# A change to a kernel

A Trainium2 kernel in raw Bass. Each change is traced through the code before it is run; then its result is given, and at the end why.

## The inputs

From the reference program:

~~~python
D_MODEL = 1024
BATCH = 1
SEQ = 1024
DEPTH = 1
ATTN_HEAD_DIM = 64
ATTN_HEADS_PER_GROUP = 4
ATTN_GROUPS = ((128, 1), (512, 4), (2048, 16))
N_ATTN_GROUPS = 3
ATTN_HEADS = ATTN_HEADS_PER_GROUP * N_ATTN_GROUPS
ATTN_WIDTH = ATTN_HEADS * ATTN_HEAD_DIM
ATTN_OUT_WIDTH = ATTN_HEADS_PER_GROUP * ATTN_HEAD_DIM
ATTN_BLOCK = 128
DN_HEADS = 4
DN_HEAD_DIM = 128
DN_WIDTH = DN_HEADS * DN_HEAD_DIM
DN_CONV = 4
DN_CHUNK = 64
D_FF = 2816
FFN_CONV = 3
NORM_EPS = 1e-6
IN_SIZES = (ATTN_WIDTH, ATTN_WIDTH, ATTN_WIDTH,
            3 * DN_WIDTH,
            DN_HEADS, DN_HEADS,
            DN_WIDTH,
            D_MODEL, D_MODEL)
IN_WIDTH = sum(IN_SIZES)
kernel_name = "hybrid_dilated_attn_gated_deltanet_convglu"
_drawn_inputs = setup_inputs
def setup_inputs(seed: int = 0) -> dict:
    key = jax.random.key(seed)
    ks = jax.random.split(key, 20)
    f32 = jnp.float32
    def nrm(k, shape, scale):
        return jax.random.normal(k, shape, f32) * scale
    dt = jnp.exp(jax.random.uniform(ks[5], (DEPTH, DN_HEADS), f32)
                 * (jnp.log(0.1) - jnp.log(0.001)) + jnp.log(0.001))
    return {
        "x": nrm(ks[0], (BATCH, SEQ, D_MODEL), 1.0),
        "norm1_w": 1.0 + nrm(ks[1], (DEPTH, D_MODEL), 0.02),
        "w_in": nrm(ks[2], (DEPTH, D_MODEL, IN_WIDTH), D_MODEL ** -0.5),
        "dn_conv_w": nrm(ks[3], (DEPTH, DN_CONV, 3 * DN_WIDTH), DN_CONV ** -0.5),
        "dn_a_log": jnp.log(jax.random.uniform(ks[4], (DEPTH, DN_HEADS), f32, 1.0, 16.0)),
        "dn_dt_bias": dt + jnp.log(-jnp.expm1(-dt)),
        "dn_onorm_w": 1.0 + nrm(ks[6], (DEPTH, DN_HEAD_DIM), 0.02),
        "w_pa": nrm(ks[7], (DEPTH, ATTN_OUT_WIDTH, D_MODEL), ATTN_OUT_WIDTH ** -0.5),
        "w_pb": nrm(ks[8], (DEPTH, DN_WIDTH, D_MODEL), DN_WIDTH ** -0.5),
        "w_o": nrm(ks[9], (DEPTH, D_MODEL, D_MODEL), D_MODEL ** -0.5),
        "norm2_w": 1.0 + nrm(ks[10], (DEPTH, D_MODEL), 0.02),
        "w_up": nrm(ks[11], (DEPTH, D_MODEL, 2 * D_FF), D_MODEL ** -0.5),
        "ffn_conv_w": nrm(ks[12], (DEPTH, FFN_CONV, 2 * D_FF), FFN_CONV ** -0.5),
        "ffn_conv_b": nrm(ks[13], (DEPTH, 2 * D_FF), 0.01),
        "w_down": nrm(ks[14], (DEPTH, D_FF, D_MODEL), D_FF ** -0.5),
        "final_norm_w": 1.0 + nrm(ks[15], (D_MODEL,), 0.02),
    }
def setup_inputs(seed=0):
    import zlib
    import numpy as np
    out = dict(_drawn_inputs(seed))
    spreads = {}
    factors = {'norm1_w': 4.433,
     'dn_onorm_w': 7.956,
     'norm2_w': 13.966,
     'ffn_conv_b': 27.247,
     'final_norm_w': 8.183}
    for name, (base, spread) in spreads.items():
        noise = np.random.default_rng([zlib.crc32(name.encode()), seed]).standard_normal(out[name].shape)
        drawn = base * np.exp(spread * noise) if base else spread * noise
        out[name] = __import__('jax').numpy.asarray(drawn.astype(out[name].dtype))
    for name, factor in factors.items():
        out[name] = (out[name] * factor).astype(out[name].dtype)
    return out
~~~

## The kernel

This version passes the check below. Parts that the changes do not touch are left out, as marked.

~~~python
from contextlib import ExitStack
import concourse.bass as bass
from concourse import mybir
F32 = mybir.dt.float32
F32R = mybir.dt.float32r
ALU = mybir.AluOpType
ACT = mybir.ActivationFunctionType
AX = mybir.AxisListType.X
P = 128
S = 1024
D = 1024
NT = S // P
KT = D // P
HALF = 512
EPS = 1e-6
# ... lines 16 to 24 left out
NH = 4
# ... lines 26 to 33 left out
FT = FF // P
# ... lines 35 to 40 left out
OL_AT, OH_AT, PRAW_AT, LAST_ROW_AT = 158880, 183456, 208288, 224672
# ... lines 42 to 51 left out
        for kind, col in (("q", COL_Q), ("k", COL_K), ("v", COL_V)):
# ... lines 53 to 71 left out
OFF_PE = ("nv", "load", "ml", "sv0", "sv1", "sv2", "ts", "tl", "ex")
# ... lines 73 to 75 left out
def mixer_schedule(jobs):
    dn = dn_stages()
    items = [("w", 0)]
    ready = []
    units = att_units()
    combine = {}
    free_slot = 0
# ... lines 83 to 88 stand in the diff
            if n and k == 2:
                pk, pt, _ = jobs[n - 1]
# ... lines 91 to 114 left out
            if n == len(jobs) - 1 and k == 4:
                items += [("gload", 0), ("gload", 1)]
            slot = n * KT + k
            if kind == "gate" and t == 0 and k == 0:
# ... lines 119 to 124 stand in the diff
                        start = (n + 1 + i // 2 * 2) * KT
                        combine.setdefault(start, []).append(("cmbA", i))
# ... lines 127 to 133 stand in the diff
                    items.append(("dn",) + dn.pop(0))
                while dn and dn[0][0] in OFF_PE:
                    items.append(("dn",) + dn.pop(0))
# ... lines 137 to 139 left out
def count(seq):
    return {key: n + 1 for n, key in enumerate(seq)}
def build(nc, x, norm1_w, w_in, dn_conv_w, dn_a_log, dn_dt_bias, dn_onorm_w, w_pa, w_pb, w_o,
# ... lines 143 to 145 left out
    w_in2, w_pa2, w_pb2, w_o2, w_up2, w_dn2 = w_in[0], w_pa[0], w_pb[0], w_o[0], w_up[0], w_down[0]
    conv_d = nc.dram_tensor("conv_d", [4 * NH, P, S], F32, kind="Internal").ap()
    og_d = nc.dram_tensor("og_d", [NG, S, AH * OC], F32, kind="Internal").ap()
    ob_d = nc.dram_tensor("ob_d", [NH, P, S], F32, kind="Internal").ap()
# ... lines 150 to 155 stand in the diff
        top.enter_context(nc.allow_non_contiguous_dma(reason="a few small parameter rows"))
        def sem(name):
            return top.enter_context(nc.semaphore(name))
        def psum(name, cols=HALF):
            return top.enter_context(nc.psum_tensor(name, [P, cols], F32))
        def sb(ctx, name, shape, dt=F32):
            return ctx.enter_context(nc.sbuf_tensor(name, shape, dt))
        acc = [psum("acc0", S), psum("acc1", S)]
        bank_ab = psum("bank_ab", S)
        bank_a, bank_b = bank_ab[:, 0:HALF], bank_ab[:, HALF:S]
        att_ps = psum("att_ps", S)
        every = [acc[0][:, 0:HALF], acc[0][:, HALF:S], acc[1][:, 0:HALF], acc[1][:, HALF:S],
                 bank_a[:, :], bank_b[:, :], att_ps[:, 0:HALF], att_ps[:, HALF:S]]
        ident = sb(top, "ident", [P, P])
        ones = sb(top, "ones", [P, P])
        prm = sb(top, "prm", [P, PT_COLS])
        small = sb(top, "small", [P, 32])
        xh_at = nc.sbuf_base
        xh = sb(top, "xh", [P, KT, S], F32R)
        xl_at = nc.sbuf_base
        xl = sb(top, "xl", [P, KT, S], F32R)
        ring = (sb(top, "w_raw", [P, 2, KT, P]), sb(top, "w_high", [P, 2, KT, P], F32R),
                sb(top, "w_low", [P, 2, KT, P], F32R))
# ... lines 179 to 181 left out
        ups = UpRoom(nc, sem, xh, xh_at, xl, xl_at, ring, u_ring[0], nc.sbuf_base)
        mixed, places, ready = mixer(nc, sem, sb, acc, bank_ab, att_ps, ident, ones, prm, small, xh, xl, xd,
              norm1_w, norm2_w, dn_conv_w, ffn_conv_w, ffn_conv_b, w_in2, dn_a_log, dn_dt_bias, dn_onorm_w, conv_d, og_d, ob_d, gate_d, m_d, t_d,
# ... lines 185 to 191 stand in the diff
        KB = 1024
        half = KT // 2
# ... lines 194 to 199 stand in the diff
        self.tiny_at = base + 48 * KB
        assert self.tiny_at + 32 <= ol_at
# ... lines 202 to 204 left out
        rows = [at("u_x03", [P, 4, KT, P], praw_at), at("u_x45", [P, 2, KT, P], oh_at + 8 * KB),
                at("u_x67", [P, 2, KT, P], ol_at + 8 * KB)]
        self.rows = [rows[0][:, st] for st in range(4)] + [rows[1 + j][:, st] for j in range(2) for st in range(2)]
        self.first_rows = [rows[0][:, 2 * j:2 * j + 2] for j in range(2)]
        self.second_rows = [rows[1][:], rows[2][:]]
        raw, wh, wl = ring
        self.raw_at = base - 3 * 8 * KB
        self.raw = [at("u_raw_even", [P, 2, KT, P], ol_at + 8 * KB), raw]
        sums_at = [oh_at + 20 * KB, oh_at + 22 * KB, last_row_at, last_row_at + 2 * KB]
        self.sums = [at(f"u_s{n + 1}", [P, half, P], sums_at[n]) for n in range(4)]
        self.low_room = [at(f"f_w_low{n}", [P, HALF], sums_at[n], F32R) for n in range(4)]
# ... lines 216 to 220 left out
        self.cv = at("u_conv", [P, 2, S], oh_at + 8 * KB)
        self.gh2 = at("f_gh", [P, 2, S], praw_at, F32R)
        self.gl2 = at("f_gl", [P, 2, S], praw_at + 8 * KB, F32R)
# ... lines 224 to 230 stand in the diff
        def t(n):
            return self.th[n][:], self.tl[n][:]
        b00, b10, b11 = block(lo, slice(0, HALF)), block(hi, slice(0, HALF)), block(hi, slice(HALF, S))
        self.moving = [b00, t(2), t(3), t(1), b10, b11, t(4)]
        self.s_full, self.s_high, self.s_low = sem("u_t_full"), sem("u_t_high"), sem("u_t_low")
        self.s_raw = s_raw
        self.s_sum, self.s_vhi, self.s_vlo = sem("u_sums"), sem("u_own_high"), sem("u_own_low")
        self.s_acc = sem("u_acc_done")
    def source(self, t, q):
        raw, half = self.raw[t % 2], KT // 2
        return [raw[:, 0, 0:half], self.sums[1][:], self.sums[2][:], self.sums[0][:], raw[:, 0, half:KT],
                self.sums[3][:], raw[:, 1, half:KT]][q]
    def load(self, sp, t, w_up2):
        for j in range(2):
            load_columns(sp, self.raw[t % 2][:, j], w_up2[:, t * P + j * FF:(t + 1) * P + j * FF], self.s_raw[t % 2])
# ... lines 246 to 248 left out
        raw, half = self.raw[t % 2], KT // 2
# ... lines 250 to 267 left out
        summed = {1: 2, 2: 3, 3: 1, 5: 4}
# ... lines 269 to 285 left out
    ss, ms, rstd, mhalf = small[:, 0:8], small[:, 8:16], small[:, 16:24], small[:, 24:32]
    raw, wh, wl = ring
# ... lines 288 to 292 left out
    s_sq, s_ms, s_rstd, s_xn = sem("n_squares"), sem("n_mean_square"), sem("n_rstd"), sem("n_scaled")
    s_tr, s_hi, s_lo, s_prm, s_prt = (sem("n_transposed"), sem("n_high"), sem("n_low"),
                                      sem("n_params_ready"), sem("n_params_transposed"))
    rows = 2 * FT
# ... lines 297 to 322 left out
        def square(i):
            act.wait_ge(s_x[i], 16)
            if i:
                act.wait_ge(s_sq, i)
            nc.scalar.activation(junk, xs[i], ACT.Square, accum_out=ss[:, i:i + 1]).then_inc(s_sq, 1)
# ... lines 328 to 356 left out
        def mean_square(i):
            dve.wait_ge(s_sq, i + 1)
            nc.vector.tensor_scalar(ms[:, i:i + 1], ss[:, i:i + 1], 1.0 / D, EPS, ALU.mult,
                                    ALU.add).then_inc(s_ms, 1)
# ... lines 361 to 445 left out
    items = mixer_schedule(jobs)
# ... lines 447 to 451 left out
    dn = [it[1:] for it in items if it[0] == "dn" and it[1] not in OFF_PE]
# ... lines 453 to 470 left out
    raw, wh, wl = ring
# ... lines 472 to 474 left out
    s_acc, s_taken = sem("m_acc_done"), sem("m_acc_taken")
# ... lines 476 to 494 left out
    s_gst = [sem("m_gate_stored0"), sem("m_gate_stored1")]
# ... lines 496 to 599 left out
        def slot(h):
            return 2 * (h % 2) + h // 2
# ... lines 602 to 1309 left out
    mixed = (x_sync, x_scalar, x_gpsimd, x_vector, x_tensor)
    assert (ol_at, oh_at, praw_at, rows_at[-1]) == (OL_AT, OH_AT, PRAW_AT, LAST_ROW_AT)
    places = (rows_at, y_at, praw_at, gates, oh, ol)
    ready = (s_taken, s_attk, att_no[("cmbT", NT - 1)], s_obl, len(ob_no), s_gst, s_co, s_gate)
    return mixed, places, ready
def merge_and_project(nc, sem, acc, every, ident, small, prm, xh, xl, w_pa2, w_pb2, w_o2, places, ready,
                      gate_d, xd, h_d, w_up2, ring, g_ring, u_ring, ups):
    ss, ms, rstd, mhalf = small[:, 0:8], small[:, 8:16], small[:, 16:24], small[:, 24:32]
# ... lines 1318 to 1322 left out
    raw, wh, wl = ring
# ... lines 1324 to 1327 left out
    s_y1, s_t, s_y2, s_yh, s_yl = (sem("g_first_term"), sem("g_second_term"), sem("g_y_ready"), sem("g_y_high"),
                                   sem("g_y_low"))
    s_praw = [sem(f"p_w_loaded{j}") for j in range(KT // PAIR)]
    s_phi, s_plo, s_x = sem("p_w_high"), sem("p_w_low"), sem("p_x_loaded")
    s_k, s_bank, s_mm, s_h = sem("p_k_done"), sem("p_bank_done"), sem("p_product"), sem("p_h_added")
    s_sq, s_ms, s_rstd, s_xn = sem("p_squares"), sem("p_mean_square"), sem("p_rstd"), sem("p_scaled")
# ... lines 1334 to 1342 left out
    xn, junk = [gates[:, 0, 0, :], gates[:, 1, 1, :]], gates[:, 0, 1, :]
    xf = ups.rows
    t2 = [[every[6], every[7]], [every[0], every[1]], [every[2], every[3]], [every[0], every[1]],
          [every[2], every[3]], [every[0], every[1]], [every[4], every[5]], [every[6], every[7]]]
    acc_a, acc_b = acc[1], acc[0]
    def slot(m):
        return (NJ + m) % 2
    def m_sync(sp):
        def load(m):
            sp.wait_ge(s_wlo, m - 1)
            load_branch_columns(sp, raw[:, slot(m)], m, w_pa2, w_pb2, s_raw[slot(m)])
            sp.wait_ge(x_gst[m % 2], 16 * ((KT + m) // 2 + 1))
            sp.wait_ge(s_y2, m - 1)
            sp.dma_start(gates[:, m % 2], gate_d.rearrange("(j m) p c -> m p j c", j=2)[m]
                         ).then_inc(s_gate[m % 2], 16)
# ... lines 1358 to 1372 left out
        for st in range(NT):
# ... lines 1374 to 1379 left out
        for st in range(NT):
# ... lines 1381 to 1386 left out
        def split(m):
            act.wait_ge(s_raw[slot(m)], 32 * (m // 2 + 1))
            act.wait_ge(s_pb, m - 1)
            nc.scalar.activation(wh[:, slot(m), 0:NW], raw[:, slot(m), 0:NW], ACT.Copy).then_inc(s_whi, 1)
# ... lines 1391 to 1414 left out
        for st in range(NT + 1):
# ... lines 1416 to 1452 left out
        for st in range(NT + 1):
# ... lines 1454 to 1484 left out
        def add(half, st):
            cols = slice(half * HALF, (half + 1) * HALF)
            nc.vector.tensor_tensor(h[st][:, cols], h[st][:, cols], every[st], ALU.add).then_inc(s_h, 1)
# ... lines 1488 to 1494 left out
        for st in range(NT):
            dve.wait_ge(s_bank, st + 1)
            add(0, st)
        for st in range(NT):
# ... lines 1499 to 1510 left out
        half = KT // 2
        def by_tile(n, j):
            return ups.tf[n][:].rearrange("p k (s c) -> p s k c", c=P)[:, 2 * j:2 * j + 2]
        def combine(n, first, second):
            for j in range(2):
                nc.vector.tensor_tensor(by_tile(n, j), first(j), second(j), ALU.subtract).then_inc(ups.s_full, 1)
# ... lines 1517 to 1589 left out
        for st in range(NT):
# ... lines 1591 to 1604 left out
    def first_half(pe, j):
        pe.wait_ge(u_wlo, j + 1)
        if j == 0:
            pe.wait_ge(s_lo, NT // 2)
        for k in range(KT):
# ... lines 1610 to 1616 stand in the diff
    s_acc = ups.s_acc
    s_prod, s_one, s_mix = sem("u_product_done"), sem("u_first_copied"), sem("u_mixed")
# ... lines 1619 to 1681 stand in the diff
        @block.sync
        def _(sp):
            x_sync(sp)
            m_sync(sp)
# ... lines 1686 to 1702 stand in the diff
            for t in range(1, FT):
# ... lines 1704 to 1733 stand in the diff
            x_scalar(act)
            m_scalar(act)
            def tap0(t, j):
                if t == 0:
                    act.wait_ge(s_acc, j + 1)
                    act.wait_ge(ups.s_full, 8)
                else:
                    act.wait_ge(s_mix, NP * t if j else NP * t - 1)
                    act.wait_ge(s_glu, t)
                w = PT_FFN + (FCONV - 1) * 2 * FT + j * FT + t
                b = PT_BIAS + j * FT + t
                nc.scalar.activation(cv[:, j, :], banks(t)[j][:], ACT.Identity, bias=prm[:, b:b + 1],
                                     scale=prm[:, w:w + 1]).then_inc(s_tap0, 1)
            def silu(t):
                act.wait_ge(s_taken, 2 * t + 1)
                nc.scalar.activation(cv[:, 0, :], cv[:, 0, :], ACT.Silu).then_inc(s_silu, 1)
# ... lines 1750 to 1785 stand in the diff
                tap0(t - 1, 1)
# ... lines 1787 to 1792 left out
                silu(t - 1)
                for q in range(1, 6):
# ... lines 1795 to 1816 stand in the diff
            x_gpsimd(pool)
            m_gpsimd(pool)
            for t in range(1, FT):
# ... lines 1820 to 1822 left out
                if t < LAST:
# ... lines 1824 to 1839 stand in the diff
                                        ALU.pow).then_inc(s_rstd, 1)
        @block.vector
        def _(dve):
            x_vector(dve)
            m_vector(dve)
            def taps(t, j):
                dve.wait_ge(s_tap0, 2 * t + 1 + j)
                for tap in (1, 2):
                    w = PT_FFN + (FCONV - 1 - tap) * 2 * FT + j * FT + t
                    ins = nc.vector.scalar_tensor_tensor(cv[:, j, tap:S], banks(t)[j][:, 0:S - tap], prm[:, w:w + 1],
                                                         cv[:, j, tap:S], ALU.mult, ALU.add)
                    if tap == 1:
                        ins.then_inc(s_tap, 1)
                        dve.wait_ge(s_tap, 2 * t + 1 + j)
                    else:
                        ins.then_inc(s_taken, 1)
            def gated(t):
                dve.wait_ge(s_taken, 2 * t + 2)
                dve.wait_ge(s_silu, t + 1)
                if t:
                    dve.wait_ge(s_gst, 16 * t)
                nc.vector.tensor_tensor(ups.glu, halves(cv[:, 0, :]), halves(cv[:, 1, :]), ALU.mult).then_inc(s_glu, 1)
            def mix(t, n):
                gate, value = banks(t)
                a, b, d, x = gate[:, 0:HALF], gate[:, HALF:S], value[:, 0:HALF], value[:, HALF:S]
                dve.wait_ge(s_prod, NP * (t - 1) + (2, 3, 4, 4, 5, 6, 7)[n])
                if n == 0:
                    dve.wait_ge(s_one, t)
                if n not in (0, 4):
                    dve.wait_ge(s_mix, NP * (t - 1) + {1: 1, 2: 1, 3: 2, 5: 3, 6: 2}[n])
# ... lines 1870 to 1892 stand in the diff
                taps(t - 1, 0)
                if t == 1:
                    mix(t, 0)
                taps(t - 1, 1)
# ... lines 1897 to 1928 stand in the diff
            x_tensor(pe)
            m_tensor(pe)
            def whole_turn():
                for j in range(2):
                    pe.wait_ge(s_wlo, j + 1)
                    for k in range(KT):
                        mm = product3(nc, acc[j], wh[:, j, k, :], wl[:, j, k, :], xh[:, k, :], xl[:, k, :],
                                      HALVES[1:2], k == 0, k == KT - 1)
                    mm.then_inc(s_acc, 1)
            def turn(t):
                gate, value = banks(t)
                a, b, d, x = gate[:, 0:HALF], gate[:, HALF:S], value[:, 0:HALF], value[:, HALF:S]
                for q, to in enumerate((a, d, b, x, a, b, d)):
# ... lines 1942 to 1948 left out
                    if q == 4:
                        pe.wait_ge(s_one, t)
                    if q == 5:
                        pe.wait_ge(s_mix, NP * (t - 1) + 2)
                    if q == 6:
                        pe.wait_ge(s_mix, NP * (t - 1) + 1)
                    high, low = ups.moving[q]
                    for k in range(KT // 2):
                        for j, (w, x) in enumerate(((ups.vh[q], high), (ups.vh[q], low), (ups.vl[q], high))):
# ... lines 1958 to 2001 stand in the diff
        "norm2_w", "w_up", "ffn_conv_w", "ffn_conv_b", "w_down", "final_norm_w"]
def kernel(**inputs):
# ... lines 2004 to 2009 left out
    for name in _INS:
        a = _np.ascontiguousarray(inputs[name])
        arrays[f"in_{name}_dram"] = a
        args.append(nc.dram_tensor(f"in_{name}_dram", a.shape, _mybir.dt.from_np(a.dtype), kind="ExternalInput").ap())
    for i, (shape, dtype) in enumerate(_OUTS):
        dt = _mybir.dt.from_np(_np.dtype(dtype))
        args.append(nc.dram_tensor(f"out_{i}_dram", shape, dt, kind="ExternalOutput").ap())
# ... lines 2017 to 2019 left out
~~~

## The check

Each version is built for the chip and then run in the instruction-level simulator with its race detector on. The run must end, and the outputs must be finite and agree with the reference within bounds. A version can fail by a data race, a semaphore race, a deadlock, NaN or inf, wrong values, a read of memory that it has not written, or a refusal by the build. The simulator fills memory that was never written with NaN and refuses most reads of bytes that still belong to an earlier tile.

## Change 1, to the kernel above

~~~diff
--- before.py
+++ after.py
@@ -83,6 +83,8 @@
     GAP = {"a_qk": 3, "a_pT": 2, "a_pv": 1}
     for n, (kind, t, _) in enumerate(jobs):
         for k in range(KT):
+            beside = bool(ready)
+            placed = False
             items.append(("mm", n, k))
             if k == 0:
                 items.append(("w", n + 1))
@@ -119,6 +121,7 @@
                 free_slot = max(free_slot, slot + 3)
             if slot >= free_slot and ready:
                 items.append(ready.pop(0))
+                placed = True
                 free_slot = slot + GAP[items[-1][0]]
                 if items[-1] == ("a_pv", units[-1]):
                     for i in range(NT):
@@ -127,7 +130,7 @@
                         combine[start + (9 if i % 2 else 4)] = [("cmb", i)]
                         combine[start + (12 if i % 2 else 7)] = [("cmbT", i)]
             items += combine.pop(slot, [])
-            if n > 1 + 3 * NH and dn and k % 2 == 1:
+            if n > 1 + 3 * NH and dn and (placed if beside else k % 2 == 1):
                 if dn[0][0] == "rest":
                     dn.pop(0)
                 else:
@@ -150,6 +153,7 @@
     gate_d = nc.dram_tensor("gate_d", [2 * KT, P, S], F32, kind="Internal").ap()
     h_d = nc.dram_tensor("h_d", [S, D], F32, kind="Internal").ap()
     glu_d = nc.dram_tensor("glu_d", [FT, P, S], F32, kind="Internal").ap()
+    gsum_d = nc.dram_tensor("gsum_d", [FT, P, HALF], F32, kind="Internal").ap()
     m_d = nc.dram_tensor("m_d", [NT, NBLK, NH, BASE, BASE], F32, kind="Internal").ap()
     t_d = nc.dram_tensor("t_d", [NT, NBLK, NH, 2, BASE, BASE], F32, kind="Internal").ap()
     with ExitStack() as top:
@@ -185,7 +189,7 @@
               w_pa2, w_pb2, ring, m_ring, g_ring)
         merged, merged_banks = merge_and_project(nc, sem, acc, every, ident, small, prm, xh, xl, w_pa2, w_pb2, w_o2, places, ready,
                                    gate_d, xd, h_d, w_up2, ring, g_ring, u_ring, ups)
-        ffn(nc, sem, sb, mixed, merged, merged_banks, acc, bank_ab, att_ps, every, prm, small, xh, xl, w_up2, w_dn2, h_d, glu_d, final_norm_w,
+        ffn(nc, sem, sb, mixed, merged, merged_banks, acc, bank_ab, att_ps, every, prm, small, xh, xl, w_up2, w_dn2, h_d, glu_d, gsum_d, final_norm_w,
             outd, ring, u_ring, xl_at, ups)
 class UpRoom:
     def __init__(self, nc, sem, xh, xh_at, xl, xl_at, ring, s_raw, base):
@@ -194,6 +198,7 @@
         def at(name, shape, offset, dt=F32):
             return nc.alloc_sbuf_tensor_at(name, shape, dt, offset=offset)
         self.t_at = base
+        self.xh_at = xh_at
         places = {1: (base, base + 8 * KB), 2: (base + 16 * KB, base + 24 * KB), 4: (base + 32 * KB, base + 40 * KB)}
         ol_at, oh_at, praw_at, last_row_at = OL_AT, OH_AT, PRAW_AT, LAST_ROW_AT
         places[3] = (ol_at, ol_at + 16 * KB)
@@ -224,7 +229,8 @@
         free_low = at("u_free_low", [P, 4, S], xl_at)
         free_high = at("u_free_high", [P, 4, S], xh_at)
         self.one, self.two, self.three, self.four = (free_low[:, k, HALF:S] for k in range(4))
-        self.glu, self.first_glu = free_high[:, 0:2, HALF:S], free_high[:, 2:4, HALF:S]
+        self.glu = free_high[:, 0:2, HALF:S]
+        self.gsum, self.gback = free_high[:, 2, HALF:S], free_high[:, 3, HALF:S]
         lo, hi = slice(0, half), slice(half, KT)
         def block(ks, cols):
             return xh[:, ks, cols], xl[:, ks, cols]
@@ -1610,7 +1616,7 @@
             product3(nc, acc[j], wh[:, j, k, :], wl[:, j, k, :], xh[:, k, :], xl[:, k, :], HALVES[0:1],
                      k == 0, k == KT - 1)
     return (m_sync, m_scalar, m_gpsimd, m_vector, m_tensor), s_f
-def ffn(nc, sem, sb, mixed, merged, merged_banks, acc, bank_ab, att_ps, every, prm, small, xh, xl, w_up2, w_dn2, h_d, glu_d, final_norm_w,
+def ffn(nc, sem, sb, mixed, merged, merged_banks, acc, bank_ab, att_ps, every, prm, small, xh, xl, w_up2, w_dn2, h_d, glu_d, gsum_d, final_norm_w,
         outd, ring, u_ring, xl_at, ups):
     raw, wh, wl = ring
     s_raw, s_whi, s_wlo = u_ring
@@ -1619,63 +1625,77 @@
     s_tap0, s_tap, s_taken = sem("u_tap0"), sem("u_tap1"), sem("u_acc_taken")
     s_silu, s_glu, s_gst = sem("u_silu"), sem("u_glu"), sem("u_glu_stored")
     NHALF = D // HALF
-    GROUP = 4
-    BODY = FT - GROUP
     LAST = FT - 1
     NP = 7
-    tail = [(1, kk) for kk in range(BODY, FT)]
-    lead = [(1, kk) for kk in range(BODY - GROUP, BODY)]
-    prep = [(0, kk) for kk in range(FT)] + [(1, kk) for kk in range(BODY - GROUP)]
-    for pair in zip(lead, tail):
-        prep += pair
-    pos = count(prep)
-    s_draw = [sem(f"f_w_loaded{j}") for j in range(4)]
-    s_dhi, s_dlo = sem("f_w_high"), sem("f_w_low")
-    s_gh, s_gl = sem("f_glu_high"), sem("f_glu_low")
+    KH = FT // 2
+    NTH = NT // 2
+    TAIL = 3
+    RING = 4
+    NS = NP * KH
+    steps = [(p, kk) for p in range(NP) for kk in range(KH)]
+    glu_summed, w_summed = (3, 5), (0, 1, 2, 6)
+    summed = [(w, p, kk) for p, kk in steps for w, ps in (("glu", glu_summed), ("w", w_summed)) if p in ps]
+    ahead = RING + 4
+    sum_no = count([("turn", t) for t in range(LAST)] + summed[0:ahead] + [("turn", LAST)] + summed[ahead:])
+    adds = []
+    for p, to in enumerate(("00", "u/01", "u/10/11", "01 11", "00", "01", "10")):
+        for i in range(NTH):
+            for name in to.replace(" ", "/").split("/"):
+                adds.append((p, i, name))
+    add_no = count(adds)
+    s_draw = [sem(f"f_loaded{j}") for j in range(RING)]
+    s_high, s_low = sem("f_high"), sem("f_low")
+    s_comb, s_sst, s_sback = sem("f_combined"), sem("f_glu_sum_stored"), sem("f_glu_sum_back")
     s_k, s_bank, s_sum = sem("f_k_done"), sem("f_bank_done"), sem("f_summed")
     s_h, s_fw = sem("f_h_loaded"), sem("f_norm_loaded")
     s_sq, s_ms, s_rstd = sem("f_squares"), sem("f_mean_square"), sem("f_rstd")
     s_first, s_y, s_y2, s_out = sem("f_first_weighted"), sem("f_scaled_first"), sem("f_scaled_second"), sem("f_out_stored")
     ss, ms, rstd, mhalf = small[:, 0:8], small[:, 8:16], small[:, 16:24], small[:, 24:32]
     KB = 1024
-    cv, gh2, gl2 = ups.cv, ups.gh2, ups.gl2
+    cv = ups.cv
     ss0 = nc.alloc_sbuf_tensor_at("f_ss0", [P, 8], F32, offset=ups.tiny_at)
-    tail_w = nc.alloc_sbuf_tensor_at("f_tail_w", [P, GROUP, 2, HALF], F32R, offset=ups.t_at)
-    glu_ring = nc.alloc_sbuf_tensor_at("f_glu_raw", [P, 4, NHALF, HALF], F32, offset=ups.t_at + 16 * KB)
-    fw = nc.alloc_sbuf_tensor_at("f_fw", [P, NHALF, HALF], F32, offset=ups.t_at + 32 * KB)
-    junk = nc.alloc_sbuf_tensor_at("f_junk", [P, HALF], F32, offset=ups.t_at + 36 * KB)
-    high_room = nc.alloc_sbuf_tensor_at("f_w_high", [P, 4, HALF], F32R, offset=ups.raw_at)
+    g_high, g_low = (room.rearrange("p a (b c) -> p (a b) c", c=HALF) for room in (ups.gh2[:], ups.gl2[:]))
+    w_high = nc.alloc_sbuf_tensor_at("f_w_high", [P, RING, HALF], F32R, offset=ups.raw_at)
+    room = nc.alloc_sbuf_tensor_at("f_raw", [P, RING, 3, HALF], F32, offset=OL_AT)
+    t1 = nc.alloc_sbuf_tensor_at("f_t1", [P, KH, HALF], F32, offset=ups.t_at + 16 * KB)
+    t2 = nc.alloc_sbuf_tensor_at("f_t2", [P, KH, HALF], F32, offset=ups.xh_at)
+    running = nc.alloc_sbuf_tensor_at("f_running", [P, NTH, HALF], F32, offset=ups.xh_at + 2 * KH * KB)
+    fw = nc.alloc_sbuf_tensor_at("f_fw", [P, NHALF, HALF], F32, offset=ups.raw_at + 8 * KB)
+    junk = nc.alloc_sbuf_tensor_at("f_junk", [P, HALF], F32, offset=ups.raw_at + 12 * KB)
     rows_of_h = nc.alloc_sbuf_tensor_at("f_h", [P, NT, NHALF, HALF], F32, offset=xl_at)
     h = [rows_of_h[:, st] for st in range(NT)]
     def banks(t):
         return (bank_ab, att_ps) if t % 2 else (acc[0], acc[1])
-    def quarter(t, s):
-        return t[:, s // 2, 4 * (s % 2):4 * (s % 2) + 4, :].rearrange("p a c -> p (a c)")
-    def draw(p):
-        return quarter(ups.raw[0], (p - 1) % 4)
-    def dhi(half, kk):
-        if (half, kk) in tail:
-            return tail_w[:, kk - BODY, 0, :]
-        return high_room[:, (half * FT + kk) % 4, :]
-    def dlo(half, kk):
-        if (half, kk) in tail:
-            return tail_w[:, kk - BODY, 1, :]
-        return ups.low_room[(half * FT + kk) % 4][:]
-    def graw(p):
-        return ups.first_glu if p == 1 else glu_ring[:, (p - 2) % 4]
-    def loaded(eng, p):
-        eng.wait_ge(s_draw[(p - 1) % 4], 32 * ((p - 1) // 4 + 1))
-    def gh(half, kk):
-        return xh[:, 2 * (kk - BODY), :] if (half, kk) in tail else gh2[:, (half * FT + kk) % 2, :]
-    def gl(half, kk):
-        return xh[:, 2 * (kk - BODY) + 1, :] if (half, kk) in tail else gl2[:, (half * FT + kk) % 2, :]
+    def row_banks(p):
+        return every[NTH:NT] if p % 2 else every[0:NTH]
+    def result(i, name):
+        if name == "u":
+            return running[:, i, :]
+        return h[NTH * int(name[0]) + i][:, int(name[1]), :]
+    def early(st):
+        return 0 if st < NTH else 1
+    early_end = [add_no[4, st, "00"] if st < NTH else add_no[3, st - NTH, "11"] for st in range(NT)]
+    late_end = [add_no[5, st, "01"] if st < NTH else add_no[6, st - NTH, "10"] for st in range(NT)]
+    squares = [(0, st) for st in (4, 5, 6, 7, 0, 1, 2, 3)] + [(1, st) for st in range(NT)]
+    square_no = count(squares)
+    def slot(n):
+        return room[:, n % RING]
+    loads = [3 if p == 5 else 2 for p, _ in steps]
+    def loaded(eng, n):
+        eng.wait_ge(s_draw[n % RING], 16 * sum(loads[n % RING:n + 1:RING]))
+    def glu_raw(n):
+        return slot(n)[:, 0, :]
+    def w_raw(n):
+        p, kk = steps[n]
+        return t2[:, kk, :] if p == 1 else t1[:, kk, :] if p == 3 else slot(n)[:, 1, :]
     def halves(ap):
         return ap.rearrange("p (a c) -> p a c", a=NHALF)
     def wait_used(eng, n):
-        if n == FT - 1:
-            eng.wait_ge(s_bank, NT)
+        p, kk = steps[n]
+        if kk == KH - 1:
+            eng.wait_ge(s_bank, NTH * (p + 1))
         else:
-            eng.wait_ge(s_k, n + 1 if n < FT else n)
+            eng.wait_ge(s_k, p * (KH - 1) + kk + 1)
     x_sync, x_scalar, x_gpsimd, x_vector, x_tensor = mixed
     m_sync, m_scalar, m_gpsimd, m_vector, m_tensor = merged
     with nc.Block() as block:
@@ -1686,17 +1706,38 @@
             def store_glu(t):
                 sp.wait_ge(s_glu, t + 1)
                 sp.dma_start(halves(glu_d[t]), ups.glu).then_inc(s_gst, 16)
-            def load(p):
-                half, kk = prep[p - 1]
-                if p > 4:
-                    sp.wait_ge(s_dlo, p - 4)
-                sp.dma_start(draw(p), w_dn2[kk * P:(kk + 1) * P, half * HALF:(half + 1) * HALF]
-                             ).then_inc(s_draw[(p - 1) % 4], 16)
-                if half == 0:
-                    sp.wait_ge(s_gst, 16 * (kk + 1))
-                if p > 5:
-                    sp.wait_ge(s_gl, p - 4)
-                sp.dma_start(graw(p), halves(glu_d[kk])).then_inc(s_draw[(p - 1) % 4], 16)
+            def store_sum(t):
+                sp.wait_ge(s_comb, sum_no["turn", t])
+                sp.dma_start(gsum_d[t], ups.gsum).then_inc(s_sst, 16)
+            def load_back(t):
+                sp.wait_ge(s_sst, 16 * (t - KH + 1))
+                sp.wait_ge(s_comb, t)
+                sp.dma_start(ups.gback, gsum_d[t - KH]).then_inc(s_sback, 16)
+            def load(n):
+                p, kk = steps[n]
+                if n >= RING:
+                    sp.wait_ge(s_low, 2 * (n - RING + 1))
+                first, second = slice(0, HALF), slice(HALF, S)
+                tile = kk + KH if p in (4, 5, 6) else kk
+                done = s_draw[n % RING]
+                if p in (1, 2):
+                    t = kk + KH if p == 1 else kk
+                    sp.wait_ge(s_sst, 16 * (t + 1))
+                    sp.dma_start(glu_raw(n), gsum_d[t]).then_inc(done, 16)
+                else:
+                    sp.wait_ge(s_gst, 16 * (tile + 1))
+                    sp.dma_start(glu_raw(n), glu_d[tile][:, second if p in (3, 6) else first]).then_inc(done, 16)
+                if p == 3:
+                    sp.wait_ge(s_gst, 16 * FT)
+                    sp.dma_start(slot(n)[:, 1, :], glu_d[kk + KH][:, second]).then_inc(done, 16)
+                    return
+                if p == 5:
+                    sp.dma_start(slot(n)[:, 2, :], gsum_d[kk + KH]).then_inc(done, 16)
+                r = (kk if p in (0, 2) else kk + KH) * P
+                if p == 0:
+                    sp.dma_start(slot(n)[:, 1:3, :], halves(w_dn2[r:r + P, :])).then_inc(done, 16)
+                else:
+                    sp.dma_start(slot(n)[:, 1, :], w_dn2[r:r + P, second if p in (1, 5) else first]).then_inc(done, 16)
             sp.wait_ge(ups.s_full, 8)
             sp.wait_ge(ups.s_vlo, 1)
             ups.load(sp, 2, w_up2)
@@ -1704,30 +1745,32 @@
                 sp.wait_ge(ups.s_vlo, NP * t)
                 if t + 2 < FT:
                     ups.load(sp, t + 2, w_up2)
-                if t == LAST - 1:
-                    load(1)
                 store_glu(t - 1)
-            sp.wait_ge(s_prod, NP * (LAST - 1) + 2)
-            for p in range(2, 5):
-                load(p)
-            store_glu(LAST)
-            for p in range(5, len(prep) + 1):
-                load(p)
-                if p == 5:
+                store_sum(t - 1)
+                if t >= KH:
+                    load_back(t)
+            sp.wait_ge(s_prod, NP * (LAST - 1) + 3)
+            for n in range(NS):
+                if n == 2 * RING:
+                    store_glu(LAST)
+                    store_sum(LAST)
+                load(n)
+                if n == 2 * RING:
                     sp.wait_ge(s_prod, NP * LAST)
                     sp.wait_ge(s_mix, NP * LAST)
-                if p < 5 + NT:
-                    st = p - 5
+                if 2 * RING <= n < 2 * RING + NT:
+                    st = n - 2 * RING
                     sp.dma_start(h[st], halves(h_d[st * P:(st + 1) * P, :])).then_inc(s_h, 16)
-                if p == 5 + NT:
+                if n == 2 * RING + NT:
                     sp.dma_start(fw[:], final_norm_w.rearrange("(a c) -> a c", a=NHALF).unsqueeze(0)
                                  .to_broadcast([P, NHALF, HALF])).then_inc(s_fw, 16)
             for st in range(NT):
                 rows = halves(outd[st * P:(st + 1) * P, :])
+                e = early(st)
                 sp.wait_ge(s_y2, st + 1)
-                sp.dma_start(rows[:, 1, :], h[st][:, 1, :]).then_inc(s_out, 16)
+                sp.dma_start(rows[:, 1 - e, :], h[st][:, 1 - e, :]).then_inc(s_out, 16)
                 sp.wait_ge(s_y, st + 1)
-                sp.dma_start(rows[:, 0, :], h[st][:, 0, :]).then_inc(s_out, 16)
+                sp.dma_start(rows[:, e, :], h[st][:, e, :]).then_inc(s_out, 16)
             sp.wait_ge(s_out, 32 * NT)
         @block.scalar
         def _(act):
@@ -1750,36 +1793,34 @@
             def first_copy(t):
                 act.wait_ge(s_prod, NP * (t - 1) + 1)
                 nc.scalar.activation(ups.one, banks(t)[0][:, 0:HALF], ACT.Copy).then_inc(s_one, 1)
-            def glu_high(p):
-                half, kk = prep[p - 1]
-                n = half * FT + kk
-                loaded(act, p)
-                if (half, kk) not in tail and n >= 2:
-                    wait_used(act, n - 2)
-                if prep[p - 1] == tail[0]:
+            def split(n):
+                p, kk = steps[n]
+                loaded(act, n)
+                if n >= RING:
+                    wait_used(act, n - RING)
+                else:
+                    act.wait_ge(ups.s_vlo, NP * LAST)
+                for what, to, src in (("w", w_high[:, n % RING, :], w_raw(n)), ("glu", g_high[:, n % RING, :], glu_raw(n))):
+                    if (what, p, kk) in sum_no and not (what == "w" and p == 0):
+                        act.wait_ge(s_comb, sum_no[what, p, kk])
+                    nc.scalar.activation(to, src, ACT.Copy).then_inc(s_high, 1)
+            def square(late, st):
+                act.wait_ge(s_sum, (late_end if late else early_end)[st])
+                if square_no[late, st] > 1:
+                    act.wait_ge(s_sq, square_no[late, st] - 1)
+                half = 1 - early(st) if late else early(st)
+                to = ss if late else ss0
+                nc.scalar.activation(junk[:], h[st][:, half, :], ACT.Square, accum_out=to[:, st:st + 1]).then_inc(s_sq, 1)
+            def keep(i):
+                act.wait_ge(s_bank, i + 1)
+                if i == 0:
                     act.wait_ge(s_prod, NP * LAST)
-                    act.wait_ge(s_gst, 16 * FT)
-                nc.scalar.activation(halves(gh(half, kk)), graw(p), ACT.Copy).then_inc(s_gh, 1)
-            def down_high(p):
-                half, kk = prep[p - 1]
-                n = half * FT + kk
-                loaded(act, p)
-                if (half, kk) not in tail:
-                    if n >= 4:
-                        wait_used(act, n - 4)
-                    else:
-                        act.wait_ge(ups.s_vlo, NP * LAST)
-                nc.scalar.activation(dhi(half, kk), draw(p), ACT.Copy).then_inc(s_dhi, 1)
-            def square(half, st):
-                act.wait_ge(s_sum, half * NT + st + 1)
-                if half or st:
-                    act.wait_ge(s_sq, half * NT + st)
-                to = ss if half else ss0
-                nc.scalar.activation(junk[:], h[st][:, half, :], ACT.Square, accum_out=to[:, st:st + 1]).then_inc(s_sq, 1)
+                nc.scalar.activation(running[:, i, :], row_banks(0)[i], ACT.Copy).then_inc(s_one, 1)
             def scale_first(st):
                 act.wait_ge(s_rstd, st + 1)
-                act.wait_ge(s_first, st + 1)
-                nc.scalar.activation(h[st][:, 0, :], h[st][:, 0, :], ACT.Copy,
+                act.wait_ge(s_first, square_no[0, st])
+                e = early(st)
+                nc.scalar.activation(h[st][:, e, :], h[st][:, e, :], ACT.Copy,
                                      scale=rstd[:, st:st + 1]).then_inc(s_y, 1)
             tap0(0, 0)
             for t in range(1, FT):
@@ -1795,22 +1836,33 @@
                     if t < LAST:
                         act.wait_ge(s_prod, NP * (t - 1) + q + 1)
                         ups.high(nc, act, t + 1, q)
-                if t == LAST:
-                    for p in (1, 2):
-                        down_high(p)
-                        glu_high(p)
-                tap0(t, 0)
-            tap0(LAST, 1)
-            silu(LAST)
-            for p in range(3, len(prep) + 1):
-                down_high(p)
-                glu_high(p)
-                if prep[p - 1][0] == 1 and 2 <= prep[p - 1][1] < 2 + NT:
-                    square(0, prep[p - 1][1] - 2)
-            for st in range(NT + 1):
+                if t < LAST:
+                    tap0(t, 0)
+            for n in range(NS):
+                p, kk = steps[n]
+                split(n)
+                if n == RING - 1:
+                    tap0(LAST, 0)
+                if n == RING:
+                    tap0(LAST, 1)
+                if n == RING + 1:
+                    silu(LAST)
+                i = kk - RING - 1
+                if 0 <= i < NTH:
+                    if p == 1:
+                        keep(i)
+                    if p == 4:
+                        square(0, NTH + i)
+                    if p == 5:
+                        square(0, i)
+                    if p == 6:
+                        square(1, i)
+            for st in range(NTH):
+                scale_first(st)
+            for st in range(NTH, NT + 1):
                 if st < NT:
                     square(1, st)
-                if st:
+                if st > NTH:
                     scale_first(st - 1)
         @block.gpsimd
         def _(pool):
@@ -1824,16 +1876,11 @@
                     ups.add_up(nc, pool, t + 1, (1, 2, 3, 4))
                     for q in range(6):
                         ups.low(nc, pool, t + 1, q)
-            for p in range(1, len(prep) + 1):
-                half, kk = prep[p - 1]
-                pool.wait_ge(s_gh, p)
-                nc.gpsimd.tensor_tensor(halves(gl(half, kk)), graw(p), halves(gh(half, kk)).bitcast(F32),
-                                        ALU.subtract).then_inc(s_gl, 1)
-                if half == 1 and 6 <= kk < 6 + NT:
-                    st = kk - 6
-                    pool.wait_ge(s_fw, 16)
-                    pool.wait_ge(s_sq, st + 1)
-                    nc.gpsimd.tensor_tensor(h[st][:, 0, :], h[st][:, 0, :], fw[:, 0, :], ALU.mult).then_inc(s_first, 1)
+            pool.wait_ge(s_fw, 16)
+            for late, st in squares[0:NT]:
+                e = early(st)
+                pool.wait_ge(s_sq, square_no[late, st])
+                nc.gpsimd.tensor_tensor(h[st][:, e, :], h[st][:, e, :], fw[:, e, :], ALU.mult).then_inc(s_first, 1)
             for st in range(NT):
                 pool.wait_ge(s_ms, st + 2)
                 nc.gpsimd.tensor_tensor(rstd[:, st:st + 1], ms[:, st:st + 1], mhalf[:, 0:1],
@@ -1870,23 +1917,72 @@
                 to, full, part = [(ups.two, ups.one, d), (ups.three, ups.two, b), (ups.four, ups.two, x),
                                   (x, ups.three, x), (a, ups.one, a), (b, ups.four, b), (d, ups.three, d)][n]
                 nc.vector.tensor_tensor(to, full, part, ALU.add).then_inc(s_mix, 1)
-            def down_low(p):
-                half, kk = prep[p - 1]
-                dve.wait_ge(s_dhi, p)
-                nc.vector.tensor_tensor(dlo(half, kk), draw(p), dhi(half, kk).bitcast(F32),
-                                        ALU.subtract).then_inc(s_dlo, 1)
-            def add(half, st):
-                dve.wait_ge(s_bank, half * NT + st + 1)
-                nc.vector.tensor_tensor(h[st][:, half, :], h[st][:, half, :], every[st], ALU.add
-                                        ).then_inc(s_sum, 1)
+            def glu_sum(t):
+                first, second = ups.glu[:, 0, :], ups.glu[:, 1, :]
+                dve.wait_ge(s_glu, t + 1)
+                if t:
+                    dve.wait_ge(s_sst, 16 * t)
+                if t < KH:
+                    nc.vector.tensor_tensor(ups.gsum, first, second, ALU.subtract).then_inc(s_comb, 1)
+                else:
+                    dve.wait_ge(s_sback, 16 * (t - KH + 1))
+                    nc.vector.tensor_tensor(ups.gsum, second, ups.gback, ALU.subtract).then_inc(s_comb, 1)
+            def combine(n):
+                p, kk = steps[n]
+                glu, w, more = (slot(n)[:, j, :] for j in range(3))
+                for what, to, x, y, op in {
+                        0: [("w", t1[:, kk, :], more, w, ALU.subtract)],
+                        1: [("w", t2[:, kk, :], w, t1[:, kk, :], ALU.subtract)],
+                        2: [("w", w, t2[:, kk, :], w, ALU.subtract)],
+                        3: [("glu", glu, glu, w, ALU.add)],
+                        5: [("glu", glu, glu, more, ALU.subtract)],
+                        6: [("w", w, w, t2[:, kk, :], ALU.subtract)]}.get(p, []):
+                    loaded(dve, n)
+                    if p == 0 and kk == KH - 3:
+                        dve.wait_ge(s_prod, NP * LAST)
+                    if p == 1:
+                        dve.wait_ge(s_comb, sum_no["w", 0, kk])
+                        if kk == 0:
+                            dve.wait_ge(s_gst, 16 * FT)
+                            dve.wait_ge(s_sst, 16 * FT)
+                    if p == 2:
+                        dve.wait_ge(s_comb, sum_no["w", 1, kk])
+                    nc.vector.tensor_tensor(to, x, y, op).then_inc(s_comb, 1)
+            def lows(n):
+                for j, (to, src, high) in enumerate(((ups.low_room[n % RING][:], w_raw(n), w_high[:, n % RING, :]),
+                                                     (g_low[:, n % RING, :], glu_raw(n), g_high[:, n % RING, :]))):
+                    dve.wait_ge(s_high, 2 * n + j + 1)
+                    nc.vector.tensor_tensor(to, src, high.bitcast(F32), ALU.subtract).then_inc(s_low, 1)
+            def prepare(n):
+                if n + 1 < NS:
+                    combine(n + 1)
+                lows(n)
+            def add(p, i):
+                dve.wait_ge(s_bank, NTH * p + i + 1)
+                if p == 1:
+                    dve.wait_ge(s_one, LAST + i + 1)
+                bank = row_banks(p)[i]
+                mine = [key[2] for key in adds if key[0:2] == (p, i)]
+                for name in mine:
+                    to = result(i, name)
+                    before = [add_no[key] for key in adds[0:add_no[p, i, name] - 1] if key[1:] == (i, name)]
+                    if before:
+                        dve.wait_ge(s_sum, before[-1])
+                    if name != "u" and "u" in mine:
+                        dve.wait_ge(s_sum, add_no[p, i, "u"])
+                        part = running[:, i, :]
+                    else:
+                        part = bank
+                    nc.vector.tensor_tensor(to, to, part, ALU.add).then_inc(s_sum, 1)
             def mean_square(st):
-                dve.wait_ge(s_sq, NT + st + 1)
+                dve.wait_ge(s_sq, square_no[1, st])
                 nc.vector.tensor_scalar(ms[:, st:st + 1], ss[:, st:st + 1], 1.0 / D, ss0[:, st:st + 1], ALU.mult,
                                         ALU.add).then_inc(s_ms, 1)
             def scale_second(st):
                 dve.wait_ge(s_rstd, st + 1)
-                nc.vector.scalar_tensor_tensor(h[st][:, 1, :], h[st][:, 1, :], rstd[:, st:st + 1], fw[:, 1, :], ALU.mult,
-                                               ALU.mult).then_inc(s_y2, 1)
+                late = 1 - early(st)
+                nc.vector.scalar_tensor_tensor(h[st][:, late, :], h[st][:, late, :], rstd[:, st:st + 1], fw[:, late, :],
+                                               ALU.mult, ALU.mult).then_inc(s_y2, 1)
             for t in range(1, FT):
                 if t > 1:
                     mix(t - 1, 6)
@@ -1897,32 +1993,49 @@
                 if t > 1:
                     mix(t, 0)
                 gated(t - 1)
-                for n in range(1, 6):
-                    mix(t, n)
-            for p in (1, 2):
-                down_low(p)
-            mix(LAST, 6)
-            taps(LAST, 0)
-            taps(LAST, 1)
-            gated(LAST)
-            early = pos[(1, 1)]
-            for p in range(3, early + 1):
-                down_low(p)
-            dve.wait_ge(s_h, 16 * NT)
-            for st in range(NT):
-                add(0, st)
-            for p in range(early + 1, len(prep) + 1):
-                down_low(p)
-            dve.wait_ge(s_sq, NT)
-            nc.vector.tensor_scalar(ss0[:], ss0[:], 1.0 / D, EPS, ALU.mult, ALU.add).then_inc(s_ms, 1)
-            dve.wait_ge(s_ms, 1)
-            dve.wait_ge(s_fw, 16)
-            for st in range(NT + 2):
+                if t < LAST:
+                    for n in range(1, 4):
+                        mix(t, n)
+                    glu_sum(t - 1)
+                    mix(t, 4)
+                    mix(t, 5)
+                else:
+                    glu_sum(t - 1)
+                    for n in range(1, 4):
+                        mix(t, n)
+            combine(0)
+            for n in range(NS):
+                p, kk = steps[n]
+                prepare(n)
+                if n < 3:
+                    mix(LAST, 4 + n)
+                if n == RING:
+                    taps(LAST, 0)
+                if n == RING + 1:
+                    taps(LAST, 1)
+                if n == ahead - 2:
+                    gated(LAST)
+                    glu_sum(LAST)
+                if p and RING <= kk < RING + NTH:
+                    if p == 1 and kk == RING:
+                        dve.wait_ge(s_h, 16 * NT)
+                    add(p - 1, kk - RING)
+                if p == NP - 1:
+                    if kk == KH - 2:
+                        dve.wait_ge(s_sq, NT)
+                        nc.vector.tensor_scalar(ss0[:], ss0[:], 1.0 / D, EPS, ALU.mult, ALU.add).then_inc(s_ms, 1)
+                        dve.wait_ge(s_ms, 1)
+                        dve.wait_ge(s_fw, 16)
+                        for st in range(NTH):
+                            mean_square(st)
+            for st in range(NTH):
+                scale_second(st)
+            for st in range(NTH, NT + 2):
                 if st < NT:
-                    add(1, st)
-                if 1 <= st <= NT:
+                    add(NP - 1, st - NTH)
+                if NTH < st <= NT:
                     mean_square(st - 1)
-                if st >= 2:
+                if st >= NTH + 2:
                     scale_second(st - 2)
         @block.tensor
         def _(pe):
@@ -1958,44 +2071,45 @@
                             mm = nc.tensor.matmul(to, w[:, k, :], x[:, k, :], start=k == 0 and j == 0,
                                                   stop=k == KT // 2 - 1 and j == 2)
                     mm.then_inc(s_prod, 1)
-            def down(half, kk, st):
-                rows = slice(st * P, (st + 1) * P)
-                a, b = gh(half, kk), gl(half, kk)
-                for n, (x, w) in enumerate(((a, dhi(half, kk)), (a, dlo(half, kk)), (b, dhi(half, kk)))):
-                    mm = nc.tensor.matmul(every[st], x[:, rows], w, start=kk == 0 and n == 0,
-                                          stop=kk == FT - 1 and n == 2)
+            def down(n, i):
+                p, kk = steps[n]
+                rows = slice(i * P, (i + 1) * P)
+                a, b = g_high[:, n % RING, :], g_low[:, n % RING, :]
+                c, d = w_high[:, n % RING, :], ups.low_room[n % RING][:]
+                for j, (x, w) in enumerate(((a, c), (a, d), (b, c))):
+                    mm = nc.tensor.matmul(row_banks(p)[i], x[:, rows], w, start=kk == 0 and j == 0,
+                                          stop=kk == KH - 1 and j == 2)
                 return mm
-            def ready(half, kk):
-                pe.wait_ge(s_gl, pos[(half, kk)])
-                pe.wait_ge(s_dlo, pos[(half, kk)])
+            def ready(n):
+                pe.wait_ge(s_low, 2 * n + 2)
+            def bank_free(p, i):
+                if p < 2:
+                    pe.wait_ge(s_taken, 2 * (LAST - 1 + p) + 1 + i // 2)
+                else:
+                    last = [n for key, n in add_no.items() if key[0:2] == (p - 2, i)]
+                    pe.wait_ge(s_sum, max(last))
+                    if p == 2:
+                        pe.wait_ge(s_one, LAST + i + 1)
             whole_turn()
             pe.wait_ge(merged_banks, 2 * NT)
             for t in range(1, FT):
                 turn(t)
-            pieces = [(kk, tiles) for tiles in ((0, 1, 2, 3), (4, 5), (6, 7)) for kk in (0, 1)]
-            for n, (kk, tiles) in enumerate(pieces):
-                ready(0, kk)
-                pe.wait_ge(s_taken, 2 * LAST + n // 2)
-                for st in tiles:
-                    mm = down(0, kk, st)
-                if n >= 4:
+            for n in range(NS - TAIL):
+                p, kk = steps[n]
+                ready(n)
+                for i in range(NTH):
+                    if kk == 0:
+                        bank_free(p, i)
+                    mm = down(n, i)
+                    if kk == KH - 1:
+                        mm.then_inc(s_bank, 1)
+                if kk < KH - 1:
                     mm.then_inc(s_k, 1)
-            for half in range(NHALF):
-                for kk in range(0 if half else 2, BODY if half else FT):
-                    ready(half, kk)
-                    for st in range(NT):
-                        if half and kk == 0:
-                            pe.wait_ge(s_sum, st + 1)
-                        mm = down(half, kk, st)
-                        if not half and kk == FT - 1:
-                            mm.then_inc(s_bank, 1)
-                    if half or kk < FT - 1:
-                        mm.then_inc(s_k, 1)
-            for _, kk in tail:
-                ready(1, kk)
-            for st in range(NT):
-                for _, kk in tail:
-                    mm = down(1, kk, st)
+            for i in range(NTH):
+                for n in range(NS - TAIL, NS):
+                    if i == 0:
+                        ready(n)
+                    mm = down(n, i)
                 mm.then_inc(s_bank, 1)
 _OUTS = [((1, S, D), "float32")]
 _INS = ["x", "norm1_w", "w_in", "dn_conv_w", "dn_a_log", "dn_dt_bias", "dn_onorm_w", "w_pa", "w_pb", "w_o",
~~~

### Trace

1. The diff, in order.
- `mixer_schedule`: a "dn" item goes beside a placed attention unit while `ready` was non-empty, else on odd `k`.
- `gsum_d` [FT, P, HALF] in DRAM, passed to `ffn`.
- `UpRoom`: `xh_at` kept; `first_glu` becomes `gsum` and `gback` (xh k=2,3, second half).
- `ffn` set-up: 7 products of 11 steps (NS=77), rings of 4, new SBUF views `f_raw`, `f_t1`, `f_t2`, `f_running`, moved `fw`/`junk`, new semaphores.
- Sync: `store_sum`, `load_back`, new `load(n)`.
- Scalar: `split`, `square`, `keep`, `scale_first`.
- GpSimd: the low parts move to Vector; norm-weight products are reordered.
- Vector: `glu_sum`, `combine`, `lows`, `add`, reordered tail.
- Tensor: `down(n, i)`, `bank_free`, tail of 3.

2. Scheduler. GAP is 3, 2, 1, so a waiting unit is placed about every two slots on average, close to the odd-k rate. Lines 137-139 and the consumers are left out. Nothing printed breaks, but the effect on mixer ordering stays open.

3. Is the algebra right? Let A11, A21 be the token halves of `glu_d[kk]`, A12, A22 those of tile kk+11. `gsum[t<11]` = A11-A21 (S3); later `second - gback` = A22-S3 (S2).
- p0: A11·B11; `more - w` gives T1=B12-B11.
- p1: S2 by T2=B22-T1.
- p2: S3 by T2-B11 = B22-B12.
- p3: (A21+A22) by T1.
- p4: A12·B21.
- p5: (A12-S2)·B22.
- p6: A22·(B21-T2).

Outputs: 00 = p0+p4; 01 = (p0+p1)+p3+p5; 11 = (p0+p1+p2)+p3; 10 = (p0+p1+p2)+p6. That is Winograd's scheme with the signs correct, and row choice `kk if p in (0, 2)` fits p2's B11.

4. Does `sum_no` match Vector's order? It lists turns 0..20 (21), then 8 sums, turn 21, the rest. Vector runs `glu_sum(0..20)`, `combine(0)`, then `prepare(0..6)` adds combines 1..7; `n == ahead - 2` is n=6, then `glu_sum(LAST)`. Eight sums precede it, so turn 21 is increment 30. It matches.

5. `gback`/`gsum` lifetimes. First trip t=1: `store_sum(0)` waits `s_comb`≥1. Middle trip t=11: `load_back(11)` waits `s_sst`≥16, `s_comb`≥11, loads row 0; `glu_sum(11)` waits `s_sback`≥16. Last: `load_back(21)` loads row 10 and `glu_sum(21)` waits 176 = 16·11. `gsum` is rewritten only after `s_sst`≥16·t, so one store is in flight and the count is unambiguous. The `glu` half-blocks lie in xh k 0..3, second half, not among `moving`'s b00, b10, b11.

6. Can `store_sum(t-1)` block its own supply? `glu_sum(t-1)` follows `mix(t,3)`, which needs product 4 of turn t. Sync waited `s_vlo` ≥ 7t before that, so turn t's weights exist, and load t+2 is already issued. No cycle.

7. Space reused by `f_raw`: 4·3·2 KiB = 24576 bytes; 158880+24576 = 183456 = OH_AT, an exact fit. It covers operand 3 (ol+0, ol+16 KiB) and even raw (ol+8 KiB). Operand 3 is `moving[2]`; Sync waits `s_prod` ≥ 140+3, so q=2 of turn 21 has finished. Even raw last served turn 20, and `s_vlo` ≥ 147 was waited.

8. `f_t1`: t_at+16 to t_at+38 KiB. kk 0..7 covers operand 2, done at q=1. kk=8 reaches operand 4, read at q=6; `if p == 0 and kk == KH - 3` waits `s_prod` ≥ 147. `f_t2` (22 KiB of xh) overlaps glu, gsum and gback; at p=1, kk=0 Vector waits 16·22 on `s_gst` and `s_sst`. `running` occupies xh+22..30 KiB, after `s_prod` ≥ 147. `fw`/`junk` lie in the ring's high part; `fw` is loaded at n=16, after the n=8 waits on all products, and `junk` is first written at p=4.

9. Ring counts. Two DMAs per step, three at p=5; `loaded` sums them per slot. `load(n)` for n≥4 waits `s_low` ≥ 2(n-3), so step n-4 is fully consumed: `lows` follows `s_high`, which follows the load. The high rings wait `wait_used(n-4)`: step 10 uses `s_bank`≥4, step 11 `s_k`≥11, step 72 `s_k`≥67; the loop reaches 73 and supplies it. In-place sums are gated by `s_comb` before `split`; p3 reads t1 without its own wait, but Scalar already waited for T2 of the same kk, later than T1.

10. The change of phase, for a deadlock. Scalar: splits 0-3, `tap0(LAST,0)` (`s_mix`≥146, `s_glu`≥21), split 4, `tap0(LAST,1)`, split 5, `silu`. Vector: mixes 4, 5, 6 at n=0, 1, 2, taps at n=4, 5, `gated` at n=6. `lows(4)` needs split 4, which needs `s_k`≥1: step 0 in acc banks, free at `s_taken` 41/42 from turn 20. None of it waits on later taps. p1's banks wait for 43/44, supplied at n=4, 5. Sync stops at n=8 for `s_glu` 22, for which loads 0..7 suffice. It closes.

11. `add`/`bank_free`. Vector adds product p-1 at kk 4..7 of p, in `adds` order. Product 2 reuses banks 0-3 after `s_sum` of `add(0,i)` and `s_one` ≥ 22+i (21 first copies plus keeps). Each accumulating name waits for its previous add.

12. Can `keep(i)` and `add(0, i)` meet? Both read `every[i]` after `s_bank`≥i+1; Vector at n=15+i, Scalar after split 16+i. Split 16+i waits for `combine(16+i)`, issued just before the add, so nothing orders the two reads. The Trainium skill's PSUM page says Scalar and Vector reading one bank × quadrant at once raises a collision on the chip, reads included. No bytes are written by either, so it is not an ordinary data race; whether the simulator's detector flags read against read is not shown. This remains a real hazard.

13. Tail. Squares go (0,4..7), (0,0..3), (1,0..7). Early ends: "11" of p3 for st≥4, "00" of p4 for st<4; late ends p5 and p6. `s_first` follows the `squares` order, and `scale_first` waits `square_no[0, st]`. Mean squares 0-3 at n=75 need `s_sq` 9..12, whose squares come by n=74. Mean squares 4-7, `scale_second` 0..7 and both output halves each run once. The step-74..76 tail has its three operands in distinct ring slots.

14. New operands: GpSimd touches only SBUF; `keep` and `add` take one PSUM input; matmul outputs are 512 columns. These are legal.

15. Weighing: data flow, counts and space close. The riskiest new overwrite is `f_t2` on the glu room, closed by the two 16·FT waits. What remains is step 12's concurrent reads of one bank, possible rather than certain to be reported, and the unseen mixer consumers of step 2. The forecast is a pass, with a bank conflict the main alternative.

Verdict before the run: it passes the check (chance of passing: 67 in 100).

### Result

The version failed with a data race.

~~~text
PsumBankConflict: PSUM bank conflict (core 0): Activation READ(acc0) and the earlier DVE READ(acc0) both use PSUM bank 0, partitions 0-31, and nothing orders them: the earlier instruction is DVE instruction #1095 and engine Activation is only synchronized with DVE instructions through #1092.
Prior Instruction I-6566 : DVE TensorTensor wait:S[f_bank_done]>=1 out=[dt.float32@f_h_105_set:[[8192, 128], [1, 512]]] in=[dt.float32@f_h_105_set:[[8192, 128], [1, 512]], dt.float32@acc0_set:[[1024, 128], [1, 512]]] op=AluOpType.add  update:S[f_summed]++1
Current Instruction I-2804 : ACT Activation wait:S[u_product_done]>=147 out=[dt.float32@f_running_102_set:[[2048, 128], [1, 512]]] in=[dt.float32@acc0_set:[[1024, 128], [1, 512]], 0, 1, 0] func=ActivationFunctionType.Copy  update:S[u_first_copied]++1
~~~

## Trying a fix

Step 12 found it. The earlier DVE #1095 is `add(0, 0)`; Activation I-2804 is `keep(0)`, both on PSUM bank 0. `combine(16)` fits #1092, below two `lows`. The repair needs an edge for each `i`: `keep` waits on `s_sum`, already supplied one turn earlier.

~~~diff
--- before.py
+++ after.py
@@ -1813,4 +1813,5 @@
                 nc.scalar.activation(junk[:], h[st][:, half, :], ACT.Square, accum_out=to[:, st:st + 1]).then_inc(s_sq, 1)
             def keep(i):
+                act.wait_ge(s_sum, add_no[0, i, "00"])
                 act.wait_ge(s_bank, i + 1)
                 if i == 0:
~~~

`add_no[0, i, "00"]` is i+1, so each `keep(i)` follows `add(0, i)`. That add needs only splits through 15+i and the h rows, while `keep(i)` follows split 16+i, so no cycle forms. `add(1, i)` and product 2 already wait for the kept copies. No count or room changes. Other Scalar bank reads precede `taps` through `s_tap0`. The main risk is a fault hidden later, in the tail or the numerical bounds. Chance of passing: 82 in 100.

The patched version passed the check.

The pass confirms that the new `s_sum` wait orders the two reads for all four `i`; the patched version was not run on a chip. It cures the fault and gives up only the overlap of each copy with its add; the `s_bank` wait stays, now implied. The forecast's "needs only splits through 15+i and the h rows" is incomplete: that add also waits for `s_bank`. No other printed place needs the same edge.

## Why change 1 failed

The deciding rule is in the message and in the Trainium skill's PSUM page: two engines on one bank and quadrant need an order, reads included. A shared `s_bank` wait orders each read only after the matmul. Before the change Vector's `add` alone read these banks after `s_bank`, so no second reader existed. On a chip, overlapping reads could give an error status and mostly wrong read data.

The trace in hindsight. Step 12 found the exact pair, and step 15 kept it only as the main alternative to a pass. Step 12 said it is "not an ordinary data race" and that "whether the simulator's detector flags read against read is not shown". The check's list names a data race without naming bank conflicts, but the result files the conflict there. The cited page counts reads against reads as collisions and step 12 had found no order between the pair, so the forecast should have been a failure.

Step 15 called it "possible rather than certain to be reported". The printed waits settle that: the latest Vector instruction that a Scalar wait reaches before `keep(i)` is `combine(16+i)`, which stands before `add(0, i)`, and `add(0, i)` does not wait on `s_one`. So the order is missing on every schedule, whether or not the reads overlap in time.

Step 6 says that `glu_sum(t-1)` follows `mix(t,3)`. That holds for `t < LAST`; at `t == LAST` the `else` branch issues `glu_sum(t - 1)` before mixes 1 to 3. It then needs less, so the step's conclusion that no cycle forms stands.

A recount of steps 3, 9 and 10 agrees: the seven products, the waits 11 and 67, and the `s_taken` values 41 to 44 hold. Step 2's open point about the scheduler is no second fault in the result; the patched version keeps that scheduler and passes.

To carry over. When a change lets two engines access one PSUM bank in the same 32-partition quadrant, reads included, check that a wait or a chain of waits puts one access after the other. Here a shared wait on the matmul's semaphore ordered each read after the write but left the two reads in conflict.
